# A change to a kernel

A Trainium2 kernel in Tile for eight cores. Each change is traced through the code before it is run; then its result is given, and at the end why.

## The inputs

From the reference program:

~~~python
D_MODEL = 1024
BATCH = 1
SEQ = 256
DEPTH = 1
D_MIX = D_MODEL
N_ATTN_HEADS = 8
ATTN_HEAD_DIM = 64
D_ATTN = N_ATTN_HEADS * ATTN_HEAD_DIM
D_POOL = D_MIX - D_ATTN
POOL_WINDOWS = (2, 4, 8, 16)
N_POOL_GROUPS = len(POOL_WINDOWS)
POOL_GROUP_DIM = D_POOL // N_POOL_GROUPS
D_IN = 3 * D_ATTN + D_POOL
MOBA_BLOCK = 256
MOBA_TOPK = 3
Q_CHUNK = 32
N_MEM = 256
XA_HEADS = 4
XA_HEAD_DIM = D_MODEL // XA_HEADS
D_FF = 2816
MACARON_WEIGHT = 0.5
RMS_EPS = 1e-6
kernel_name = "hybrid_moba_pool_macaron_block"
_drawn_inputs = setup_float32
def setup_float32(seed: int = 0) -> dict:
    key = jax.random.key(0)
    ks = jax.random.split(key, 24)
    def nrm(k, shape, fan_in):
        return jax.random.normal(k, shape, jnp.float32) * fan_in ** -0.5
    def gain(k, shape):
        return 1.0 + 0.1 * jax.random.normal(k, shape, jnp.float32)
    L = DEPTH
    return {
        "x": jax.random.normal(ks[0], (BATCH, SEQ, D_MODEL), jnp.float32),
        "mem": jax.random.normal(ks[1], (BATCH, N_MEM, D_MODEL), jnp.float32),
        "ffn1_pre_g": gain(ks[2], (L, D_MODEL)),
        "ffn1_w_gate": nrm(ks[3], (L, D_MODEL, D_FF), D_MODEL),
        "ffn1_w_up": nrm(ks[4], (L, D_MODEL, D_FF), D_MODEL),
        "ffn1_w_down": nrm(ks[5], (L, D_FF, D_MODEL), D_FF),
        "ffn1_post_g": gain(ks[6], (L, D_MODEL)),
        "mix_pre_g": gain(ks[7], (L, D_MODEL)),
        "w_in": nrm(ks[8], (L, D_MODEL, D_IN), D_MODEL),
        "pool_w": nrm(ks[9], (L, N_POOL_GROUPS, POOL_GROUP_DIM, POOL_GROUP_DIM), POOL_GROUP_DIM),
        "pool_scale": gain(ks[10], (L, D_POOL)),
        "w_out": nrm(ks[11], (L, D_MIX, D_MODEL), D_MIX),
        "mix_post_g": gain(ks[12], (L, D_MODEL)),
        "xa_pre_g": gain(ks[13], (L, D_MODEL)),
        "mem_g": gain(ks[14], (L, D_MODEL)),
        "xa_wq": nrm(ks[15], (L, D_MODEL, XA_HEADS * XA_HEAD_DIM), D_MODEL),
        "xa_wkv": nrm(ks[16], (L, D_MODEL, 2 * XA_HEADS * XA_HEAD_DIM), D_MODEL),
        "xa_wo": nrm(ks[17], (L, XA_HEADS * XA_HEAD_DIM, D_MODEL), XA_HEADS * XA_HEAD_DIM),
        "xa_post_g": gain(ks[18], (L, D_MODEL)),
        "ffn2_pre_g": gain(ks[19], (L, D_MODEL)),
        "ffn2_w_gate": nrm(ks[20], (L, D_MODEL, D_FF), D_MODEL),
        "ffn2_w_up": nrm(ks[21], (L, D_MODEL, D_FF), D_MODEL),
        "ffn2_w_down": nrm(ks[22], (L, D_FF, D_MODEL), D_FF),
        "ffn2_post_g": gain(ks[23], (L, D_MODEL)),
    }
def setup_float32(seed=0):
    import zlib
    import numpy as np
    out = dict(_drawn_inputs(seed))
    spreads = {}
    factors = {}
    for name, (base, spread) in spreads.items():
        noise = np.random.default_rng([zlib.crc32(name.encode()), seed]).standard_normal(out[name].shape)
        drawn = base * np.exp(spread * noise) if base else spread * noise
        out[name] = __import__('jax').numpy.asarray(drawn.astype(out[name].dtype))
    for name, factor in factors.items():
        out[name] = (out[name] * factor).astype(out[name].dtype)
    return out
def setup_inputs():
    return {k: jnp.asarray(v).astype(jnp.bfloat16) for k, v in setup_float32(0).items()}
~~~

## The kernel

This version passes the check below.

~~~python
import numpy as np
import ml_dtypes
import concourse.bass as bass
from concourse import mybir
BF = mybir.dt.bfloat16
F32 = mybir.dt.float32
ALU = mybir.AluOpType
ACT = mybir.ActivationFunctionType
AX = mybir.AxisListType
EPS = 1e-6
C8 = ("core_a", "core_b", "hbm")
C4 = ("core_a", "core_b")
FW = (128, 128, 96)
NH, TW, OW = 2, 128, 16
def input_shard_spec():
    return {
        "ffn1_w_gate": (None, None, C8),
        "ffn1_w_up": (None, None, C8),
        "ffn1_w_down": (None, C8, None),
        "ffn2_w_gate": (None, None, C8),
        "ffn2_w_up": (None, None, C8),
        "ffn2_w_down": (None, C8, None),
        "pool_w": (None, C4, None, "hbm"),
        "pool_scale": (None, C8),
        "xa_wq": (None, None, C4),
        "xa_wo": (None, C4, None),
    }
def _tables():
    s = np.arange(256)[:, None]
    t = np.arange(256)[None, :]
    pool = np.zeros((8, 256, 256), np.float32)
    for c in range(8):
        w = (2, 4, 8, 16)[c // 2]
        inside = (s <= t) & (s > t - w)
        pool[c] = np.where(inside, 1.0 / np.minimum(t + 1, w), 0.0) - (s == t)
    bias = np.zeros((8, 256, 256), np.float32)
    q, k = s, t
    for h in range(8):
        slope = 2.0 ** (-(h + 1))
        bias[h] = np.where(k <= q, -slope * (q - k), -1e30)
    return pool.astype(ml_dtypes.bfloat16), bias.astype(ml_dtypes.bfloat16)
def kernel(tc, ins, outs):
    nc = tc.nc
    V, S, T, G = nc.vector, nc.scalar, nc.tensor, nc.gpsimd
    pool_np, bias_np = _tables()
    pool_tab = nc.inline_tensor(pool_np.reshape(8 * 256, 256), name="pooltab")
    bias_tab = nc.inline_tensor(bias_np.reshape(8 * 256, 256), name="biastab")
    ident_tab = nc.inline_tensor(np.eye(128, dtype=ml_dtypes.bfloat16), name="identtab")
    pid = nc.partition_id()
    SYNC = mybir.DependencyInfo(mybir.DependencyClass.Sync, mybir.DependencyReason.DATA)
    ET = mybir.EngineType
    H = range(2)
    with (
        tc.sbuf_pool(name="w", bufs=1) as wp,
        tc.sbuf_pool(name="a", bufs=1) as ap_,
        tc.sbuf_pool(name="t", bufs=4) as tp,
        tc.psum_pool(name="ps", bufs=1) as pp,
    ):
        def bank(shape, dt=F32):
            return pp.tile(shape, dt, name="bank", tag="bank", bufs=7)
        first = {}
        def mm(tile, out, lhsT, rhs, stop):
            f = first.get(id(tile))
            i = T.matmul(out, lhsT=lhsT, rhs=rhs, start=f is None, stop=stop, skip_group_check=True)
            if f is None:
                first[id(tile)] = (i, tile)
            return i
        def rbuf(name, f, dt=BF):
            return ap_.tile([128, 8, f], dt, name=name)
        bufs = {}
        for h in H:
            for n in ("a2a0", "ag0", "a2a1", "ag2", "a2a3"):
                bufs[n, h] = rbuf(f"{n}_{h}", 128)
            bufs["ago", h] = ap_.tile([64, 8, 256], BF, name=f"ago_{h}")
            for n in ("rb1", "rb3"):
                bufs[n, h] = rbuf(f"{n}_{h}", OW, F32)
        xin = ap_.tile([128, 2, 8, 128], BF, name="xin")
        rin = ap_.tile([128, 2, 8, OW], F32, name="rin")
        for h in H:
            bufs["ag1", h] = xin[:, h]
            bufs["rb2", h] = rin[:, h]
        bufs["a2a2"] = rbuf("a2a2", 128)
        keys = list(bufs)
        def full(b):
            return b if isinstance(b, bass.AP) else b[:]
        trig = {}
        with (
            tc.collective(replica_groups=[list(range(8))], shared_outs=[full(bufs[k]) for k in keys], sems=len(keys)) as cc,
            tc.manual_schedule(engines={ET.PE, ET.DVE, ET.Activation, ET.SP, ET.Pool}),
        ):
            sem = dict(zip(keys, cc.sems))
            def send(key, src, **pattern):
                d = full(bufs[key])
                inc = cc.remote_dma_broadcast_einops(d, src, remote_sem=sem[key], **pattern)
                for i in reversed(nc.cur_bb.bb.instructions):
                    if "Hostgen" in type(i).__name__:
                        trig[key] = i
                        break
                cc.wait_inc(sem[key], inc, acquire=[d])
                return bufs[key]
            def gather(key, src):
                return send(key, src, repeat="R p f -> S p R f")
            def alltoall(key, src):
                return send(key, src, rearrange="R p S f -> S p R f")
            x_tm = wp.tile([128, 2, 1024], BF, name="x_tm")
            ident = wp.tile([128, 128], BF, name="ident")
            g1row = wp.tile([8, 128], BF, name="g1row")
            xo_tm = wp.tile([32, 1024], BF, name="xo_tm")
            S.preload_act_table_set("natural_log_exp_and_others")
            S.dma_start(out=ident[:], in_=ident_tab[:, :])
            S.dma_start(out=g1row[:], in_=ins["ffn1_pre_g"][0].rearrange("(r c) -> r c", r=8))
            xv = ins["x"][0].rearrange("(a p) d -> p a d", p=128)
            for h in H:
                nc.sync.dma_start(out=x_tm[:, h, :], in_=xv[:, h, :])
            zero = wp.tile([128, 512], BF, name="zero")
            V.memset(zero[:], 0.0)
            psrow = wp.tile([1, 128], BF, name="psrow")
            V.memset(psrow[:], 0.0)
            grow = wp.tile([64, 128], BF, name="grow")
            gnames = ["ffn1_post_g", "mix_pre_g", "mix_post_g", "xa_pre_g", "xa_post_g", "ffn2_pre_g", "ffn2_post_g", "mem_g"]
            for i, n in enumerate(gnames):
                G.dma_start(out=grow[8 * i : 8 * i + 8, :], in_=ins[n][0].rearrange("(r c) -> r c", r=8))
            G.dma_start(out=psrow[:, 64:128], in_=ins["pool_scale"][:, :])
            def ld(out, in_, after=None):
                i = nc.sync.dma_start(out=out, in_=in_)
                if after is not None:
                    tc.add_manual_dep(i.ins, after.name, SYNC, reason="pace")
                return i
            def load_gu(n, step, after=None):
                wg = wp.tile([128, 8, 352], BF, name=f"wg{n}")
                wu = wp.tile([128, 8, 352], BF, name=f"wu{n}")
                gv = ins[f"ffn{n}_w_gate"][0].rearrange("(k p) f -> p k f", p=128)
                uv = ins[f"ffn{n}_w_up"][0].rearrange("(k p) f -> p k f", p=128)
                for k in range(0, 8, step):
                    ld(wg[:, k : k + step, :], gv[:, k : k + step, :], after)
                    ld(wu[:, k : k + step, :], uv[:, k : k + step, :], after)
                return wg, wu
            def load_d(n, after=None):
                wd = wp.tile([128, 3, 1024], BF, name=f"wd{n}")
                dv = ins[f"ffn{n}_w_down"][0]
                for i, fw in enumerate(FW):
                    ld(wd[0:fw, i, :], dv[i * 128 : i * 128 + fw, :], after)
                return wd
            wg1, wu1 = load_gu(1, 2)
            wd1 = load_d(1)
            for h in H:
                S.dma_start(out=xo_tm[16 * h : 16 * h + 16, :], in_=ins["x"][0][bass.ds(pid * 16 + h * 128, 16), :])
            wi = ins["w_in"][0].rearrange("(k p) n -> p k n", p=128)
            wqk = wp.tile([128, 8, 128], BF, name="wqk")
            wvp = wp.tile([128, 8, 192], BF, name="wvp")
            ld(wqk[:, :, 0:64], wi[:, :, bass.ds(pid * 64, 64)])
            ld(wqk[:, :, 64:128], wi[:, :, bass.ds(pid * 64 + 512, 64)])
            ld(wvp[:, :, 0:64], wi[:, :, bass.ds(pid * 64 + 1024, 64)])
            ld(wvp[:, :, 64:192], wi[:, :, bass.ds((pid // 2) * 128 + 1536, 128)])
            bias = wp.tile([128, 2, 256], BF, name="bias")
            ptab = wp.tile([128, 2, 256], BF, name="ptab")
            pw = wp.tile([128, 64], BF, name="pw")
            wo1 = wp.tile([128, 1024], BF, name="wo1")
            m_tm = wp.tile([128, 2, 1024], BF, name="m_tm")
            wk_ = wp.tile([128, 8, 256], BF, name="wk_")
            wv_ = wp.tile([128, 8, 256], BF, name="wv_")
            wq = wp.tile([128, 8, 256], BF, name="wq")
            wo = wp.tile([128, 2, 1024], BF, name="wo")
            def load_tabs(after):
                ld(bias[:], bias_tab[bass.ds(pid * 256, 256), :].rearrange("(a p) t -> p a t", p=128), after)
                ld(ptab[:], pool_tab[bass.ds(pid * 256, 256), :].rearrange("(a p) t -> p a t", p=128), after)
                ld(pw[:], ins["pool_w"][0, 0], after)
            def load_wout(after):
                wov = ins["w_out"][0]
                ld(wo1[0:64, :], wov[bass.ds(pid * 64, 64), :], after)
                ld(wo1[64:128, :], wov[bass.ds(pid * 64 + 512, 64), :], after)
            def load_mem(after):
                for a in range(2):
                    ld(m_tm[:, a, :], ins["mem"][0][a * 128 : a * 128 + 128, :], after)
            def load_kv(after):
                kvv = ins["xa_wkv"][0].rearrange("(k p) n -> p k n", p=128)
                for w, off in ((wk_, 0), (wv_, 1024)):
                    for k in (0, 4):
                        ld(w[:, k : k + 4, :], kvv[:, k : k + 4, bass.ds((pid // 2) * 256 + off, 256)], after)
            def load_q(after):
                v = ins["xa_wq"][0].rearrange("(k p) n -> p k n", p=128)
                for k in (0, 4):
                    ld(wq[:, k : k + 4, :], v[:, k : k + 4, :], after)
            def load_o(after):
                for a in range(2):
                    ld(wo[:, a, :], ins["xa_wo"][0][a * 128 : a * 128 + 128, :], after)
            onesm = wp.tile([128, 128], BF, name="onesm")
            V.memset(onesm[:], 1.0 / 1024)
            ones = wp.tile([128, 128], BF, name="ones")
            V.memset(ones[:], 1.0)
            onef = wp.tile([1, 1], F32, name="onef")
            V.memset(onef[:], 1.0)
            epst = wp.tile([128, 2], F32, name="epst")
            V.memset(epst[:, 0:1], EPS)
            V.memset(epst[:, 1:2], 4 * EPS)
            wps = pp.tile([128, 512], F32, name="warm", tag="warm", bufs=1)
            def warm(n, cols=256):
                for _ in range(n):
                    T.matmul(wps[:, 0:cols], lhsT=zero[:, 0:128], rhs=zero[:, 0:cols], start=True, stop=True, skip_group_check=True)
            SETS = {"exp": "natural_log_exp_and_others", "silu": "silu_and_others"}
            tab = {"kind": "exp"}
            def use_table(kind):
                S.preload_act_table_set(SETS[kind])
                tab["kind"] = kind
            def phase(kind, i):
                assert tab["kind"] == kind
            def rsqrt(out, in_, half=False):
                l = tp.tile(list(in_.shape), F32, name="lnt")
                phase("exp", S.activation(l[:], in_, ACT.Ln, scale=4.0 if half else 1.0, bias=epst[:, 1:2] if half else epst[:, 0:1]))
                phase("exp", S.activation(out, l[:], ACT.Exp, scale=-0.5))
            warm(15)
            gps = bank([128, 8], BF)
            T.transpose(gps[:], g1row[:], ident[0:8, 0:8])
            g1 = wp.tile([128, 8], F32, name="g1")
            V.tensor_copy(out=g1[:], in_=gps[:])
            xg = ap_.tile([128, 8, 256], BF, name="xg0")
            for h in H:
                for q in range(2):
                    ps = bank([128, 4, 128], BF)
                    for k in range(4):
                        T.transpose(ps[:, k, :], x_tm[:, h, (4 * q + k) * 128 : (4 * q + k) * 128 + 128], ident[:])
                    for k in range(0, 4, 2):
                        kk = 4 * q + k
                        if h == 0 or k == 2:
                            V.tensor_tensor(xg[:, kk : kk + 2, h * 128 : h * 128 + 128], ps[:, k : k + 2, :], g1[:, kk : kk + 2].unsqueeze(2).to_broadcast([128, 2, 128]), ALU.mult)
                        else:
                            for e in range(2):
                                S.activation(xg[:, kk + e, h * 128 : h * 128 + 128], ps[:, k + e, :], ACT.Copy, scale=g1[:, kk + e : kk + e + 1])
                if h == 0:
                    warm(2)
            warm(1)
            junk = ap_.tile([128, 1024], BF, name="junk")
            dg = ap_.tile([128, 2, 128], BF, name="dg")
            for h in H:
                ss = tp.tile([128, 1], F32, name="ss0")
                S.activation(junk[:], x_tm[:, h, :], ACT.Square, scale=1.0 / 32, accum_out=ss[:])
                r0 = tp.tile([128, 1], F32, name="r0")
                rsqrt(r0[:], ss[:])
                V.tensor_scalar(dg[:, h, :], ident[:], r0[:], None, ALU.mult)
            use_table("silu")
            GI = {n: i for i, n in enumerate(gnames)}
            gt = wp.tile([128, 8, 8], F32, name="gt")
            gg = wp.tile([128, 3, 8], F32, name="gg")
            pscl = wp.tile([128, 1], F32, name="pscl")
            rb0 = ap_.tile([128, 2, 128], F32, name="rb0")
            x0 = ap_.tile([128, 2, 8, OW], F32, name="x0")
            xcur = [x0]
            def gain(n):
                return gt[:, GI[n], :].unsqueeze(2).to_broadcast([128, 8, OW])
            def setup_late():
                ps = bank([128, 256])
                T.matmul(ps[:], lhsT=ones[:], rhs=dg[:].rearrange("p h t -> p (h t)"), start=True, stop=True)
                V.tensor_copy(out=rb0[:].rearrange("p h t -> p (h t)"), in_=ps[:])
                gps = bank([128, 64], BF)
                T.transpose(gps[:], grow[:], ident[0:64, 0:64])
                V.tensor_copy(out=gt[:].rearrange("p a b -> p (a b)"), in_=gps[:])
                gps = bank([128, 1], BF)
                T.transpose(gps[:], psrow[:], ident[0:1, 0:1])
                V.tensor_copy(out=pscl[:], in_=gps[:])
                ps = bank([128, 8, 32], BF)
                for k in range(8):
                    T.transpose(ps[:, k, :], xo_tm[:, k * 128 : k * 128 + 128], ident[0:32, 0:32])
                V.tensor_copy(out=x0[:].rearrange("p h k t -> p k h t"), in_=ps[:].rearrange("p k (h t) -> p k h t", h=2))
                for i in range(3):
                    V.tensor_tensor(gg[:, i, :], gt[:, 2 * i, :], gt[:, 2 * i + 1, :], ALU.mult)
            def gate_up(accs, i, u, k, rhs, wg, wu, n):
                fw = FW[i]
                mm(accs[i], accs[i][0:fw, :, u, :], (wg, wu)[u][:, k, i * 128 : i * 128 + fw],
                   rhs if n == 128 else rhs.rearrange("p (h t) -> p h t", h=2), k == 7)
            class Hid:
                def __init__(s, n, h, acc, rb):
                    s.t = ap_.tile([128, 3, TW], BF, name=f"hid{n}_{h}")
                    s.acc, s.rb, s.gu, s.sg = acc, rb, {}, {}
                def a(s, i):
                    fw = FW[i]
                    s.gu[i] = tp.tile([128, 2, TW], BF, name="gu")
                    V.tensor_tensor(s.gu[i][0:fw], s.acc(i)[0:fw], s.rb[0:fw].unsqueeze(1).to_broadcast([fw, 2, TW]), ALU.mult)
                    s.sg[i] = tp.tile([128, TW], BF, name="sg")
                    phase("silu", S.activation(s.sg[i][0:fw], s.gu[i][0:fw, 0, :], ACT.Silu))
                def b(s, i):
                    fw = FW[i]
                    V.tensor_tensor(s.t[0:fw, i, :], s.sg[i][0:fw], s.gu[i][0:fw, 1, :], ALU.mult)
            class Part:
                def __init__(s, name, key):
                    s.key = key
                    s.t = ap_.tile([128, 8, 8, OW], BF, name=f"part{name}")
                    s.ps = [bank([128, 4, TW]) for _ in range(2)]
                def mm(s, lhs, rhs, last):
                    for k in range(8):
                        mm(s.ps[k // 4], s.ps[k // 4][:, k % 4, :], lhs(k), rhs, last)
                def evac(s, q):
                    o = s.t[:, :, 4 * q : 4 * q + 4, :].rearrange("p s k t -> p k s t")
                    i_ = s.ps[q][:].rearrange("p k (s t) -> p k s t", s=8)
                    if q:
                        V.tensor_copy(out=o, in_=i_)
                    else:
                        S.activation(o, i_, ACT.Copy)
                def send(s):
                    s.r = alltoall(s.key, s.t[:].rearrange("p s k t -> p s (k t)"))
            def down(p, hid, wd, i):
                p.mm(lambda k: wd[0 : FW[i], i, k * 128 : k * 128 + 128], hid.t[0 : FW[i], i, :], i == 2)
            def tokstat(sq):
                sp = bank([128, OW])
                for k in range(8):
                    T.matmul(sp[:], lhsT=onesm[:], rhs=sq[:, k, :], start=k == 0, stop=k == 7)
                return sp
            def bc(r):
                return r[:].unsqueeze(1).to_broadcast([128, 8, OW])
            xnext = {}
            class Post:
                def __init__(s, n, h, half, gpost, gnext):
                    s.n, s.h, s.half, s.gpost, s.gnext = n, h, half, gpost, gnext
                    s.x = xcur[n][:, h]
                    if h == 0:
                        xcur.append(ap_.tile([128, 2, 8, OW], F32, name=f"x{n + 1}"))
                    s.xn = xcur[n + 1][:, h]
                def pre(s):
                    s.xgn = tp.tile([128, 8, OW], F32, name="xgn")
                    V.tensor_tensor(s.xgn[:], s.x, gain(s.gnext), ALU.mult)
                def p1(s, d, rs=range(8)):
                    s.ps = bank([128, 8, OW])
                    for r in rs:
                        T.matmul(s.ps[:].rearrange("p k t -> p (k t)"), lhsT=ident[:], rhs=d[:, r, :], start=r == rs[0], stop=r == rs[-1])
                    s.sq = tp.tile([128, 8, OW], BF, name="sq")
                    S.activation(s.sq[:], s.ps[:], ACT.Square)
                def p2(s):
                    s.sp = tokstat(s.sq)
                    s.a = tp.tile([128, 8, OW], F32, name="pa")
                    s.rf = tp.tile([128, OW], F32, name="rf")
                    if s.gnext is not None:
                        s.an = tp.tile([128, 8, OW], F32, name="pan")
                        V.tensor_tensor(s.an[:], s.ps[:], gg[:, s.n, :].unsqueeze(2).to_broadcast([128, 8, OW]), ALU.mult)
                    V.tensor_tensor(s.a[:], s.ps[:], gain(s.gpost), ALU.mult)
                    rsqrt(s.rf[:], s.sp[:], s.half)
                def final(s):
                    V.tensor_tensor(s.a[:], s.a[:], bc(s.rf), ALU.mult)
                    xo = ap_.tile([128, 2, OW, 4], BF, name=f"xo{s.h}")
                    V.tensor_tensor(xo[:].rearrange("p e t k -> p k e t"), s.a[:].rearrange("p (k e) t -> p k e t", e=2), s.x.rearrange("p (k e) t -> p k e t", e=2), ALU.add)
                    ps = bank([64, 2, 128], BF)
                    for e in range(2):
                        T.transpose(ps[:, e, :], xo[:, e].rearrange("p t k -> p (t k)"), ident[:])
                    ot = ap_.tile([64, 256], BF, name=f"ot{s.h}")
                    V.tensor_copy(out=ot[:], in_=ps[:].rearrange("p e d -> p (e d)"))
                    s.o = gather(("ago", s.h), ot[:])
                def p3(s):
                    V.tensor_tensor(s.an[:], s.an[:], bc(s.rf), ALU.mult)
                    xgo = ap_.tile([128, OW, 8], BF, name=f"xgo{s.n}_{s.h}")
                    V.tensor_tensor(xgo[:].rearrange("p t k -> p k t"), s.an[:], s.xgn[:], ALU.add)
                    gather((f"ag{s.n}", s.h), xgo[:].rearrange("p t k -> p (t k)"))
                def p4(s):
                    V.tensor_tensor(s.a[:], s.a[:], bc(s.rf), ALU.mult)
                    V.tensor_tensor(s.xn, s.a[:], s.x, ALU.add)
                    s.sq2 = tp.tile([128, 8, OW], BF, name="sq2")
                    S.activation(s.sq2[:], s.xn, ACT.Square)
                def p5(s):
                    sp2 = tokstat(s.sq2)
                    rb = ap_.tile([128, OW], F32, name=f"rbo{s.n + 1}_{s.h}")
                    rsqrt(rb[:], sp2[:])
                    gather((f"rb{s.n + 1}", s.h), rb[:])
            def posts(n, ra, rb_, half, gpost, gnext, w, f):
                A, B = Post(n, 0, half, gpost, gnext), Post(n, 1, half, gpost, gnext)
                A.pre(); B.pre()
                A.p1(*ra); f(w[0]); A.p2(); f(w[1]); B.p1(*rb_); f(w[2]); A.p3(); B.p2(); f(w[3]); A.p4(); B.p3()
                A.p5(); f(w[4]); B.p4(); f(w[5]); B.p5()
            def gk(key):
                d = bufs[key][:].rearrange("p r (t k) -> p (r t) k", k=8)
                return lambda k: d[:, :, k]
            mT = ap_.tile([128, 8, 256], BF, name="mT")
            xkT = ap_.tile([128, 2, 256], BF, name="xkT")
            xv_ = ap_.tile([128, 2, 256], BF, name="xv_")
            rm = ap_.tile([128, 2], F32, name="rm")
            dgm = ap_.tile([128, 2, 128], BF, name="dgm")
            rmb = ap_.tile([128, 256], F32, name="rmb")
            sm = ap_.tile([128, 2], F32, name="sm")
            def mem_sq(a):
                S.activation(junk[:], m_tm[:, a, :], ACT.Square, scale=1.0 / 32, accum_out=sm[:, a : a + 1])
            def mem_r():
                rsqrt(rm[:], sm[:])
                for a in range(2):
                    V.tensor_scalar(dgm[:, a, :], ident[:], rm[:, a : a + 1], None, ALU.mult)
            def mem_rb():
                ps = bank([128, 256])
                T.matmul(ps[:], lhsT=ones[:], rhs=dgm[:].rearrange("p h t -> p (h t)"), start=True, stop=True)
                V.tensor_copy(out=rmb[:], in_=ps[:])
            def mem_T(a, q):
                ps = bank([128, 4, 128], BF)
                for k in range(4):
                    T.transpose(ps[:, k, :], m_tm[:, a, (4 * q + k) * 128 : (4 * q + k) * 128 + 128], ident[:])
                for k in range(0, 4, 2):
                    kk = 4 * q + k
                    V.tensor_tensor(mT[:, kk : kk + 2, a * 128 : a * 128 + 128], ps[:, k : k + 2, :],
                                    gt[:, GI["mem_g"], kk : kk + 2].unsqueeze(2).to_broadcast([128, 2, 128]), ALU.mult)
            def kv_steps():
                ps = bank([128, 2, 256])
                for dc in range(2):
                    for k in range(8):
                        mm(ps, ps[:, dc, :], wk_[:, k, dc * 128 : dc * 128 + 128], mT[:, k, :], k == 7)
                        if (dc, k) == (1, 7):
                            V.tensor_tensor(xkT[:], ps[:], rmb[:].unsqueeze(1).to_broadcast([128, 2, 256]), ALU.mult)
                        yield
                ps = bank([128, 2, 256])
                for mc in range(2):
                    for k in range(8):
                        mm(ps, ps[:, mc, :], mT[:, k, mc * 128 : mc * 128 + 128], wv_[:, k, :], k == 7)
                        if k == 7:
                            S.activation(xv_[:, mc, :], ps[:, mc, :], ACT.Copy, scale=rm[:, mc : mc + 1])
                        yield
            kv = kv_steps()
            def fill(n):
                for i in range(n):
                    if next(kv, 0) == 0:
                        warm(n - i)
                        break
            kT = ap_.tile([64, 256], BF, name="kT")
            vp = ap_.tile([128, 2, 192], BF, name="vp")
            mixo = [ap_.tile([128, TW], BF, name=f"mixo{h}") for h in H]
            class Mix:
                def __init__(s, h):
                    s.h = h
                    s.rhs = gk(("ag0", h))
                    s.rb = bufs["rb1", h][:].rearrange("p r t -> p (r t)")
                def qk(s):
                    h = s.h
                    aqk = bank([128, TW])
                    for k in range(8):
                        T.matmul(aqk[:], lhsT=wqk[:, k, :], rhs=s.rhs(k), start=k == 0, stop=k == 7)
                    s.qT = tp.tile([64, TW], BF, name="qT")
                    V.tensor_tensor(kT[:, h * TW : h * TW + TW], aqk[64:128, :], s.rb[64:128, :], ALU.mult)
                    V.scalar_tensor_tensor(s.qT[:], aqk[0:64, :], 0.125, s.rb[0:64, :], ALU.mult, ALU.mult)
                def vp(s):
                    h = s.h
                    avp = bank([128, 192])
                    for k in range(8):
                        T.matmul(avp[:], lhsT=s.rhs(k), rhs=wvp[:, k, :], start=k == 0, stop=k == 7)
                    rp = bank([128, 1])
                    T.matmul(rp[:], lhsT=s.rb[0:1, :], rhs=onef[:], start=True, stop=True)
                    rc = tp.tile([128, 1], F32, name="rc")
                    V.tensor_copy(out=rc[:], in_=rp[:])
                    S.activation(vp[:, h, :], avp[:], ACT.Copy, scale=rc[:])
                def score(s):
                    h, n = s.h, TW * (s.h + 1)
                    sps = bank([128, 256])
                    T.matmul(sps[:, 0:n], lhsT=s.qT[:], rhs=kT[:, 0:n], start=True, stop=True)
                    s.sc = tp.tile([128, 256], F32, name="sc")
                    V.tensor_tensor(s.sc[:, 0:n], sps[:, 0:n], bias[:, h, 0:n], ALU.add)
                    s.mx = tp.tile([128, 1], F32, name="mx")
                    V.tensor_reduce(s.mx[:], s.sc[:, 0:n], AX.X, ALU.max, negate=True)
                def soft(s):
                    n = TW * (s.h + 1)
                    ex = tp.tile([128, 256], BF, name="ex")
                    zz = tp.tile([128, 1], F32, name="zz")
                    phase("exp", S.activation(ex[:, 0:n], s.sc[:, 0:n], ACT.Exp, bias=s.mx[:], accum_out=zz[:]))
                    rz = tp.tile([128, 1], F32, name="rz")
                    V.reciprocal(rz[:], zz[:])
                    s.pr = tp.tile([128, 256], BF, name="pr")
                    V.tensor_scalar(s.pr[:, 0:n], ex[:, 0:n], rz[:], None, ALU.mult)
                def av(s):
                    h = s.h
                    ptp = bank([128, 2, 128], BF)
                    for b in range(h + 1):
                        T.transpose(ptp[:, b, :], s.pr[:, b * 128 : b * 128 + 128], ident[:])
                    pT = tp.tile([128, 2, 128], BF, name="pT")
                    V.tensor_copy(out=pT[:, 0 : h + 1, :], in_=ptp[:, 0 : h + 1, :])
                    s.pT = pT
                def o(s):
                    h = s.h
                    ops_ = bank([64, TW])
                    for b in range(h + 1):
                        T.matmul(ops_[:], lhsT=vp[:, b, 0:64], rhs=s.pT[:, b, :], start=b == 0, stop=b == h)
                    S.activation(mixo[h][0:64, :], ops_[:], ACT.Copy)
                def pool1(s):
                    h = s.h
                    dps = bank([128, TW])
                    for b in range(h + 1):
                        T.matmul(dps[:], lhsT=vp[:, b, 64:192], rhs=ptab[:, b, h * TW : h * TW + TW], start=b == 0, stop=b == h)
                    s.dT = tp.tile([128, TW], BF, name="dT")
                    S.activation(s.dT[:], dps[:], ACT.Copy)
                def pool2(s):
                    yps = bank([128, TW])
                    T.matmul(yps[64:128, :], lhsT=pw[:], rhs=s.dT[:], start=True, stop=True)
                    S.activation(mixo[s.h][64:128, :], yps[64:128, :], ACT.Copy, scale=pscl[64:128, :])
                def out(s):
                    s.p = Part(f"m{s.h}", ("a2a1", s.h))
                    s.p.mm(lambda k: wo1[:, k * 128 : k * 128 + 128], mixo[s.h][:], True)
                    s.p.evac(0)
                    s.p.evac(1)
                    s.p.send()
            def cross():
                j = pid % 2
                xh = ap_.tile([128, 128, 8], BF, name="xh")
                V.tensor_copy(out=xh[:].rearrange("p t k -> p (t k)").unsqueeze(1),
                              in_=xin[:, bass.ds(j, 1), :, :].rearrange("p j r f -> p j (r f)"))
                rh = ap_.tile([128, 128], F32, name="rh")
                aq = bank([128, 2, 128])
                for k in range(8):
                    for dc in range(2):
                        mm(aq, aq[:, dc, :], wq[:, k, dc * 128 : dc * 128 + 128], xh[:, :, k], k == 7)
                V.tensor_copy(out=rh[:].unsqueeze(1), in_=rin[:, bass.ds(j, 1), :, :].rearrange("p j r t -> p j (r t)"))
                xq = ap_.tile([128, 2, 128], BF, name="xq")
                V.scalar_tensor_tensor(xq[:], aq[:], 1.0 / 16, rh[:].unsqueeze(1).to_broadcast([128, 2, 128]), ALU.mult, ALU.mult)
                warm(2)
                sps = bank([128, 256])
                for dc in range(2):
                    T.matmul(sps[:], lhsT=xq[:, dc, :], rhs=xkT[:, dc, :], start=dc == 0, stop=dc == 1)
                mx = tp.tile([128, 1], F32, name="mx")
                V.tensor_reduce(mx[:], sps[:], AX.X, ALU.max, negate=True)
                ex = tp.tile([128, 256], BF, name="ex")
                zz = tp.tile([128, 1], F32, name="zz")
                phase("exp", S.activation(ex[:], sps[:], ACT.Exp, bias=mx[:], accum_out=zz[:]))
                rz = tp.tile([128, 1], F32, name="rz")
                V.reciprocal(rz[:], zz[:])
                pr = tp.tile([128, 256], BF, name="pr")
                V.tensor_scalar(pr[:], ex[:], rz[:], None, ALU.mult)
                warm(8)
                ptp = bank([128, 2, 128], BF)
                for b in range(2):
                    T.transpose(ptp[:, b, :], pr[:, b * 128 : b * 128 + 128], ident[:])
                pT = tp.tile([128, 2, 128], BF, name="pT")
                V.tensor_copy(out=pT[:], in_=ptp[:])
                ops_ = bank([128, 2, 128])
                for dc in range(2):
                    for mc in range(2):
                        mm(ops_, ops_[:, dc, :], xv_[:, mc, dc * 128 : dc * 128 + 128], pT[:, mc, :], mc == 1)
                oT = ap_.tile([128, 2, 128], BF, name="oT")
                S.activation(oT[:, 0], ops_[:, 0], ACT.Copy)
                V.tensor_copy(out=oT[:, 1], in_=ops_[:, 1])
                warm(1)
                p = Part("x", "a2a2")
                for i in range(2):
                    p.mm(lambda k: wo[:, i, k * 128 : k * 128 + 128], oT[:, i, :], i == 1)
                p.evac(0)
                p.evac(1)
                p.send()
                return p.r
            def store(h, o):
                nc.sync.dma_start(out=outs[0][0, h * 128 : h * 128 + 128, :].rearrange("(r t) (k d) -> (t k) r d", r=8, k=4), in_=o[:])
            load_tabs(None)
            accs = [bank([128, 2, 2, TW]) for _ in FW]
            for k in range(8):
                for i in range(3):
                    for u in range(2):
                        gate_up(accs, i, u, k, xg[:, k, :], wg1, wu1, 256)
                if k == 5:
                    setup_late()
            A, B = (Hid(1, h, (lambda i, h=h: accs[i][:, h]), rb0[:, h]) for h in H)
            A.a(0); A.a(1); A.a(2); A.b(0); A.b(1); A.b(2)
            warm(3)
            PA = Part("f1_0", ("a2a0", 0))
            for i in range(3):
                down(PA, A, wd1, i)
            B.a(0); B.a(1); B.a(2); B.b(0)
            PA.evac(0); PA.evac(1); PA.send()
            B.b(1); B.b(2)
            use_table("exp")
            PB = Part("f1_1", ("a2a0", 1))
            for i in range(3):
                down(PB, B, wd1, i)
            PB.evac(0); PB.evac(1); PB.send()
            warm(6)
            load_wout(trig["a2a0", 0])
            load_mem(trig["a2a0", 0])
            posts(0, (PA.r,), (PB.r,), True, "ffn1_post_g", "mix_pre_g", (1, 2, 2, 2, 2, 2), warm)
            mem_sq(0); mem_sq(1); mem_r()
            load_kv(trig["rb1", 1])
            load_q(trig["rb1", 1])
            load_o(trig["rb1", 1])
            wg2, wu2 = load_gu(2, 2, trig["rb1", 1])
            mem_T(0, 0); mem_T(0, 1); mem_T(1, 0)
            A, B = Mix(0), Mix(1)
            A.qk(); A.vp(); A.score(); A.pool1(); A.soft(); A.pool2()
            B.qk(); A.av(); B.vp(); B.score(); A.o(); B.pool1(); A.out(); B.soft(); B.pool2()
            mem_T(1, 1); mem_rb()
            B.av(); fill(2); B.o(); fill(2); B.out()
            wd2 = load_d(2, trig["a2a1", 1])
            fill(4)
            posts(1, (A.p.r,), (B.p.r,), False, "mix_post_g", "xa_pre_g", (2, 3, 2, 2, 3, 3), fill)
            fill(12)
            xr = cross()
            warm(10)
            A, B = (Post(2, h, False, "xa_post_g", "ffn2_pre_g") for h in H)
            A.pre(); B.pre()
            A.p1(xr, range(0, 8, 2)); B.p1(xr, range(1, 8, 2)); warm(1)
            A.p2(); B.p2(); warm(3)
            A.p3(); B.p3(); A.p4(); B.p4(); warm(3); A.p5(); B.p5()
            use_table("silu")
            warm(3)
            hs = []
            for h in H:
                rhs = gk(("ag2", h))
                acc2 = [bank([128, 1, 2, TW]) for _ in FW]
                hs.append(Hid(2, h, (lambda i, a=acc2: a[i][:, 0]), bufs["rb3", h][:].rearrange("p r t -> p (r t)")))
                for i in range(3):
                    for u in range(2):
                        for k in range(8):
                            gate_up(acc2, i, u, k, rhs(k), wg2, wu2, 128)
                    hs[h].a(i)
                    if i:
                        hs[h].b(i - 1)
                hs[h].b(2)
            P = [Part(f"f2_{h}", ("a2a3", h)) for h in H]
            for i in range(3):
                down(P[0], hs[0], wd2, i)
            P[0].evac(0); P[0].evac(1); P[0].send()
            use_table("exp")
            for i in range(3):
                down(P[1], hs[1], wd2, i)
            P[1].evac(0); P[1].evac(1); P[1].send()
            warm(5)
            A, B = (Post(3, h, True, "ffn2_post_g", None) for h in H)
            A.p1(P[0].r); warm(1); A.p2(); B.p1(P[1].r); A.final(); B.p2(); B.final()
            store(0, A.o)
            store(1, B.o)
~~~

## The check

Each version is built for the chip and then run in the instruction-level simulator with its race detector on. The run must end, and the outputs must be finite and agree with the reference within bounds. A version can fail by a data race, a semaphore race, a deadlock, NaN or inf, wrong values, a read of memory that it has not written, or a refusal by the build. The simulator fills memory that was never written with NaN and refuses most reads of bytes that still belong to an earlier tile. Tile gives a tile its slot at its first write; tiles of one tag take their slots in the order in which the code first writes them, while other ready work may be reordered; a deadlock over slots is found when the kernel is built.

## Change 1, to the kernel above

~~~diff
--- before.py
+++ after.py
@@ -145,13 +145,6 @@
             wd1 = load_d(1)
             for h in H:
                 S.dma_start(out=xo_tm[16 * h : 16 * h + 16, :], in_=ins["x"][0][bass.ds(pid * 16 + h * 128, 16), :])
-            wi = ins["w_in"][0].rearrange("(k p) n -> p k n", p=128)
-            wqk = wp.tile([128, 8, 128], BF, name="wqk")
-            wvp = wp.tile([128, 8, 192], BF, name="wvp")
-            ld(wqk[:, :, 0:64], wi[:, :, bass.ds(pid * 64, 64)])
-            ld(wqk[:, :, 64:128], wi[:, :, bass.ds(pid * 64 + 512, 64)])
-            ld(wvp[:, :, 0:64], wi[:, :, bass.ds(pid * 64 + 1024, 64)])
-            ld(wvp[:, :, 64:192], wi[:, :, bass.ds((pid // 2) * 128 + 1536, 128)])
             bias = wp.tile([128, 2, 256], BF, name="bias")
             ptab = wp.tile([128, 2, 256], BF, name="ptab")
             pw = wp.tile([128, 64], BF, name="pw")
@@ -184,6 +177,15 @@
             def load_o(after):
                 for a in range(2):
                     ld(wo[:, a, :], ins["xa_wo"][0][a * 128 : a * 128 + 128, :], after)
+            load_mem(None)
+            wi = ins["w_in"][0].rearrange("(k p) n -> p k n", p=128)
+            wqk = wp.tile([128, 8, 128], BF, name="wqk")
+            wvp = wp.tile([128, 8, 192], BF, name="wvp")
+            ld(wqk[:, :, 0:64], wi[:, :, bass.ds(pid * 64, 64)])
+            ld(wqk[:, :, 64:128], wi[:, :, bass.ds(pid * 64 + 512, 64)])
+            ld(wvp[:, :, 0:64], wi[:, :, bass.ds(pid * 64 + 1024, 64)])
+            ld(wvp[:, :, 64:192], wi[:, :, bass.ds((pid // 2) * 128 + 1536, 128)])
+            load_tabs(None)
             onesm = wp.tile([128, 128], BF, name="onesm")
             V.memset(onesm[:], 1.0 / 1024)
             ones = wp.tile([128, 128], BF, name="ones")
@@ -288,15 +290,24 @@
                 def mm(s, lhs, rhs, last):
                     for k in range(8):
                         mm(s.ps[k // 4], s.ps[k // 4][:, k % 4, :], lhs(k), rhs, last)
-                def evac(s, q):
-                    o = s.t[:, :, 4 * q : 4 * q + 4, :].rearrange("p s k t -> p k s t")
-                    i_ = s.ps[q][:].rearrange("p k (s t) -> p k s t", s=8)
-                    if q:
+                def mmq(s, lhs, rhs, n):
+                    for q in range(2):
+                        for i in range(n):
+                            for k in range(4 * q, 4 * q + 4):
+                                mm(s.ps[q], s.ps[q][:, k % 4, :], lhs(i, k), rhs(i), i == n - 1)
+                        s.evac(q, 0, 2, V)
+                        s.evac(q, 2, 4, S)
+                def evac(s, q, a=0, b=4, e=None):
+                    o = s.t[:, :, 4 * q + a : 4 * q + b, :].rearrange("p s k t -> p k s t")
+                    i_ = s.ps[q][:, a:b].rearrange("p k (s t) -> p k s t", s=8)
+                    if e is V or (e is None and q):
                         V.tensor_copy(out=o, in_=i_)
                     else:
                         S.activation(o, i_, ACT.Copy)
                 def send(s):
                     s.r = alltoall(s.key, s.t[:].rearrange("p s k t -> p s (k t)"))
+            def downq(p, hid, wd):
+                p.mmq(lambda i, k: wd[0 : FW[i], i, k * 128 : k * 128 + 128], lambda i: hid.t[0 : FW[i], i, :], 3)
             def down(p, hid, wd, i):
                 p.mm(lambda k: wd[0 : FW[i], i, k * 128 : k * 128 + 128], hid.t[0 : FW[i], i, :], i == 2)
             def tokstat(sq):
@@ -386,7 +397,11 @@
                 ps = bank([128, 4, 128], BF)
                 for k in range(4):
                     T.transpose(ps[:, k, :], m_tm[:, a, (4 * q + k) * 128 : (4 * q + k) * 128 + 128], ident[:])
-                for k in range(0, 4, 2):
+                mps[a, q] = ps
+            mps = {}
+            def mem_ev(a, q, ks=(0, 2)):
+                ps = mps[a, q]
+                for k in ks:
                     kk = 4 * q + k
                     V.tensor_tensor(mT[:, kk : kk + 2, a * 128 : a * 128 + 128], ps[:, k : k + 2, :],
                                     gt[:, GI["mem_g"], kk : kk + 2].unsqueeze(2).to_broadcast([128, 2, 128]), ALU.mult)
@@ -424,6 +439,9 @@
                     aqk = bank([128, TW])
                     for k in range(8):
                         T.matmul(aqk[:], lhsT=wqk[:, k, :], rhs=s.rhs(k), start=k == 0, stop=k == 7)
+                    s.aqk = aqk
+                def qk_ev(s):
+                    h, aqk = s.h, s.aqk
                     s.qT = tp.tile([64, TW], BF, name="qT")
                     V.tensor_tensor(kT[:, h * TW : h * TW + TW], aqk[64:128, :], s.rb[64:128, :], ALU.mult)
                     V.scalar_tensor_tensor(s.qT[:], aqk[0:64, :], 0.125, s.rb[0:64, :], ALU.mult, ALU.mult)
@@ -432,6 +450,9 @@
                     avp = bank([128, 192])
                     for k in range(8):
                         T.matmul(avp[:], lhsT=s.rhs(k), rhs=wvp[:, k, :], start=k == 0, stop=k == 7)
+                    s.avp = avp
+                def vp_ev(s):
+                    h, avp = s.h, s.avp
                     rp = bank([128, 1])
                     T.matmul(rp[:], lhsT=s.rb[0:1, :], rhs=onef[:], start=True, stop=True)
                     rc = tp.tile([128, 1], F32, name="rc")
@@ -481,9 +502,7 @@
                     S.activation(mixo[s.h][64:128, :], yps[64:128, :], ACT.Copy, scale=pscl[64:128, :])
                 def out(s):
                     s.p = Part(f"m{s.h}", ("a2a1", s.h))
-                    s.p.mm(lambda k: wo1[:, k * 128 : k * 128 + 128], mixo[s.h][:], True)
-                    s.p.evac(0)
-                    s.p.evac(1)
+                    s.p.mmq(lambda i, k: wo1[:, k * 128 : k * 128 + 128], lambda i: mixo[s.h][:], 1)
                     s.p.send()
             def cross():
                 j = pid % 2
@@ -526,15 +545,11 @@
                 V.tensor_copy(out=oT[:, 1], in_=ops_[:, 1])
                 warm(1)
                 p = Part("x", "a2a2")
-                for i in range(2):
-                    p.mm(lambda k: wo[:, i, k * 128 : k * 128 + 128], oT[:, i, :], i == 1)
-                p.evac(0)
-                p.evac(1)
+                p.mmq(lambda i, k: wo[:, i, k * 128 : k * 128 + 128], lambda i: oT[:, i, :], 2)
                 p.send()
                 return p.r
             def store(h, o):
                 nc.sync.dma_start(out=outs[0][0, h * 128 : h * 128 + 128, :].rearrange("(r t) (k d) -> (t k) r d", r=8, k=4), in_=o[:])
-            load_tabs(None)
             accs = [bank([128, 2, 2, TW]) for _ in FW]
             for k in range(8):
                 for i in range(3):
@@ -548,33 +563,42 @@
             PA = Part("f1_0", ("a2a0", 0))
             for i in range(3):
                 down(PA, A, wd1, i)
-            B.a(0); B.a(1); B.a(2); B.b(0)
+            B.a(0); B.a(1); B.a(2); B.b(0); B.b(1); B.b(2)
             PA.evac(0); PA.evac(1); PA.send()
-            B.b(1); B.b(2)
             use_table("exp")
             PB = Part("f1_1", ("a2a0", 1))
-            for i in range(3):
-                down(PB, B, wd1, i)
-            PB.evac(0); PB.evac(1); PB.send()
-            warm(6)
+            downq(PB, B, wd1)
+            PB.send()
             load_wout(trig["a2a0", 0])
-            load_mem(trig["a2a0", 0])
-            posts(0, (PA.r,), (PB.r,), True, "ffn1_post_g", "mix_pre_g", (1, 2, 2, 2, 2, 2), warm)
-            mem_sq(0); mem_sq(1); mem_r()
-            load_kv(trig["rb1", 1])
-            load_q(trig["rb1", 1])
-            load_o(trig["rb1", 1])
-            wg2, wu2 = load_gu(2, 2, trig["rb1", 1])
+            MA, MB = Mix(0), Mix(1)
+            A, B = (Post(0, h, True, "ffn1_post_g", "mix_pre_g") for h in H)
             mem_T(0, 0); mem_T(0, 1); mem_T(1, 0)
-            A, B = Mix(0), Mix(1)
-            A.qk(); A.vp(); A.score(); A.pool1(); A.soft(); A.pool2()
-            B.qk(); A.av(); B.vp(); B.score(); A.o(); B.pool1(); A.out(); B.soft(); B.pool2()
-            mem_T(1, 1); mem_rb()
-            B.av(); fill(2); B.o(); fill(2); B.out()
+            A.pre(); B.pre()
+            mem_sq(0)
+            mem_ev(0, 0)
+            warm(2)
+            A.p1(PA.r); warm(1); A.p2(); warm(2)
+            mem_ev(0, 1, (0,))
+            B.p1(PB.r); warm(2); A.p3(); B.p2(); warm(2); A.p4(); B.p3(); A.p5(); warm(1)
+            B.p4()
+            MA.qk(); B.p5(); MA.vp()
+            load_kv(trig["ag0", 1])
+            load_q(trig["ag0", 1])
+            mem_T(1, 1)
+            mem_sq(1); mem_r()
+            mem_ev(0, 1, (2,)); mem_ev(1, 0)
+            MB.qk(); MA.qk_ev(); MA.score(); MA.vp_ev(); MB.vp(); MA.soft(); MA.pool1(); MB.qk_ev(); MB.score(); MB.vp_ev(); MA.pool2()
+            MA.av(); warm(1); MA.o(); MB.pool1(); MB.soft(); MA.out(); MB.pool2()
+            load_o(trig["a2a1", 0])
+            MB.av(); fill(2); MB.o(); fill(2); MB.out()
+            mem_ev(1, 1); mem_rb()
+            wg2, wu2 = load_gu(2, 2, trig["a2a1", 1])
             wd2 = load_d(2, trig["a2a1", 1])
-            fill(4)
-            posts(1, (A.p.r,), (B.p.r,), False, "mix_post_g", "xa_pre_g", (2, 3, 2, 2, 3, 3), fill)
-            fill(12)
+            fill(2)
+            A, B = (Post(1, h, False, "mix_post_g", "xa_pre_g") for h in H)
+            A.pre(); B.pre()
+            A.p1(MA.p.r); fill(2); A.p2(); fill(3); B.p1(MB.p.r); fill(2); A.p3(); B.p2(); fill(2); A.p4(); B.p3(); A.p5(); fill(3); B.p4(); fill(2); B.p5()
+            fill(10)
             xr = cross()
             warm(10)
             A, B = (Post(2, h, False, "xa_post_g", "ffn2_pre_g") for h in H)
@@ -598,13 +622,11 @@
                         hs[h].b(i - 1)
                 hs[h].b(2)
             P = [Part(f"f2_{h}", ("a2a3", h)) for h in H]
-            for i in range(3):
-                down(P[0], hs[0], wd2, i)
-            P[0].evac(0); P[0].evac(1); P[0].send()
+            downq(P[0], hs[0], wd2)
+            P[0].send()
             use_table("exp")
-            for i in range(3):
-                down(P[1], hs[1], wd2, i)
-            P[1].evac(0); P[1].evac(1); P[1].send()
+            downq(P[1], hs[1], wd2)
+            P[1].send()
             warm(5)
             A, B = (Post(3, h, True, "ffn2_post_g", None) for h in H)
             A.p1(P[0].r); warm(1); A.p2(); B.p1(P[1].r); A.final(); B.p2(); B.final()
~~~

### Trace

1. The hunks, in order.
 - The `wi`, `wqk`, `wvp` loads move below the `load_*` definitions, between `load_mem(None)` and `load_tabs(None)`. Both calls are now unpaced, and all of it is on `nc.sync`.
 - `Part` gains `mmq`. `evac` takes a k-range and an engine, so each bank of `s.ps` is evacuated in two halves by V and S. `downq` is new.
 - `mem_T` keeps only the transposes and leaves the bank in `mps`. `mem_ev` does the scaling into `mT`.
 - `Mix.qk` and `Mix.vp` are split into a matmul part and `qk_ev` / `vp_ev`; their banks live longer.
 - `Mix.out`, `cross` and the ffn2 down projections use `mmq`.
 - The main sequence is rewritten: `posts` is inlined, loads are paced by other triggers, and the `fill` counts change.

2. Moved loads. `m_tm`, `bias`, `ptab` and `pw` are created above the functions that fill them. `wqk` and `wvp` are written by the same four DMAs before `MA.qk()`. No consumer loses its writer. The later pace keys are `trig["ag0", 1]` (set in `B.p3()`), `trig["a2a1", 0]` (set in `MA.out()`) and `trig["a2a1", 1]` (set in `MB.out()`). Each is set before the `load_*` call that looks it up, so there is no KeyError. Could SP block itself? `load_wout` waits for a2a0, which needs only ffn1 data. `load_o` waits for `MA.out()`, which needs `wo1`, queued ahead of it. `wk_` and `wv_` are also ahead of it. No cycle.

3. `mmq`. For q=0, i=0, k=0 the first write of `s.ps[0]` has start=True and clears the bank's bits. k=1..3 have start=False and fall on clear bits, so they overwrite, as the Trainium skill's PSUM page states. i=1 and i=2 then add. For q=1 the second bank begins anew with its own entry in `first`. With n=1 (`Mix.out`) every column is written once. The sums are right.

4. `evac(q, 0, 2, V)` and `evac(q, 2, 4, S)`. Source `[128, 2, 128]` becomes `[128, 2, 8, 16]`, the destination slice has the same shape, and the two halves of `s.t` are disjoint. Do V and S reading one bank at once collide? The skill's PSUM page says that a ScalarE read beside a VectorE read of one bank and quadrant raises the error. Tile's bank tracker, however, serializes two engines on one bank within a tensor, and both reads are of the one tile `s.ps[q]`. That closes it.

5. Bank slots: seven. After `downq(PB)` the two PB banks have evacuations already issued. The three `mem_T` calls hold 3; `mem_ev(0, 0)` drops this to 2. `A.p1` makes 3 and `tokstat` 4; B behaves alike. `MA.qk` and `MA.vp` with `mps[0,1]` and `mps[1,0]` make 4, plus one passing `tokstat` for `B.p5`. `mem_T(1, 1)` makes 5. `mem_ev(0, 1, (2,))` and `mem_ev(1, 0)` bring 3. `MB.qk` makes 4, `MA.qk_ev` 3, the score bank 4, and `rp` in `vp_ev` 4. By `MA.out` there remain `mps[1,1]`, two Part banks and short-lived ones, then the kv bank. The count never reaches 8, so no slot wait closes on itself.

6. `mT` against `fill`. The first `fill` calls come before `mem_ev(1, 1)`. Do they read columns not yet written? `fill(2)` twice gives kv steps dc=0, k=0..3, reading `mT[:, 0..3, :]`. Those come from `mem_ev(0, 0)` and `mem_ev(1, 0)`, both earlier. `mem_ev(1, 1)` writes k=4..7 of a=1, and the next `fill(2)` reads k=4 and 5, after it. For a=0, k=4,5 come from `mem_ev(0, 1, (0,))` and k=6,7 from `mem_ev(0, 1, (2,))`. `rmb` is written by `mem_rb()` before step 16 needs it. This closes.

7. Does `fill` run the generator to its end? `kv_steps` yields 2×8 = 16 times for `xkT` and 2×8 = 16 times for `xv_`, so 32 steps. Each `next` issues one matmul, then yields.
 - Old counts: 2+2+4, then 2+3+2+2+3+3 = 15, then 12. The total is 35, so all 32 ran and the remainder became `warm`.
 - New counts: 2+2+2 = 6. The inlined line has `fill(2)`, `fill(3)`, `fill(2)`, `fill(2)`, `fill(3)`, `fill(2)` = 14, giving 20. Then `fill(10)` gives 30.
 
 No later line calls `fill` or `next(kv, ...)`; `cross()` uses only `warm`.

8. What the missing two are. Step 16 ends dc=1, k=7 and writes `xkT`. Steps 17 to 24 are mc=0, k=0..7; step 24 issues `S.activation(xv_[:, 0, :], ...)`. Steps 25 to 30 are mc=1, k=0..5. Steps 31 and 32, k=6 and k=7, never run. The evacuation `S.activation(xv_[:, mc, :], ps[:, mc, :], ...)` sits under `if k == 7`, so for mc=1 it is never emitted.

9. Who else writes `xv_[:, 1, :]`? `xv_` is its own tile in a `bufs=1` pool and has no memset; step 24's half is the only write. `cross()` then issues `mm(ops_, ops_[:, dc, :], xv_[:, mc, dc * 128 : ...], pT[:, mc, :], mc == 1)` with mc=1, reading `xv_[:, 1, 0:128]` and `xv_[:, 1, 128:256]`. These bytes have no writer on any core. The unfinished kv bank has only matmuls as accessors, so its slot is still released and no hang precedes this.

10. Remaining places. `B.b(1)` and `B.b(2)` precede `use_table("exp")`, and all of ffn1's Silu calls are before it. `qk_ev` reads `rb1` from the gathers of `A.p5` and `B.p5`, issued earlier. `kT` and `vp` halves are written before the `score`, `o` and `pool1` that read them: `MB.pool1` follows `MB.vp_ev`. In `P[0]`, `downq` reads `hid.t` after `hs[h].b(2)`. Nothing there fails sooner.

11. Weighing. The bank sharing and the slot count close. The short `fill` total is certain on every schedule and core: half of `xv_` is read in `cross()` without ever being written. The forecast is a read of never-written memory. NaN in the attention output would be the same fault seen one step later.

Verdict before the run: it reads memory that it has not written, or goes out of bounds (chance of passing: 3 in 100).

### Result

The version read memory that it had not written, or went out of bounds.

~~~text
concourse.bass_interp.WorkerFailure: Worker process crashed during simulation: 3 (exit code 1), 5 (exit code 1), 6 (exit code 1), 7 (exit code 1), 8 (exit code 1)
Worker 3 raised RuntimeError: Attempt to read data for sbuf tensor xv__283 (id: 67) accessed memory that's uninitialized
(The other workers' errors are in this exception's `raised`, and on stderr.)
~~~

## Trying a fix

Steps 7 to 9 found this. Worker 3's `xv__283` is the tile `xv_`; `xv_[:, 1, :]` has no writer because the fills stop at 30 of 32 steps. A repair must supply two more: `fill(12)` before `cross()` keeps every earlier interleaving.

~~~diff
--- before.py
+++ after.py
@@ -599,5 +599,5 @@
             A.pre(); B.pre()
             A.p1(MA.p.r); fill(2); A.p2(); fill(3); B.p1(MB.p.r); fill(2); A.p3(); B.p2(); fill(2); A.p4(); B.p3(); A.p5(); fill(3); B.p4(); fill(2); B.p5()
-            fill(10)
+            fill(12)
             xr = cross()
             warm(10)
~~~

The total becomes 6 + 14 + 12 = 32, so the last step issues the matmul with mc=1, k=7 and the activation that writes the second half of `xv_` before `cross()` reads it. The kv bank now also waits for that activation, whose inputs `rm` and the finished sums come earlier, so the seven slots should suffice. What remains is a fault in the reordered loads, sends or the cross attention onwards that the crash hid. Chance of passing: 90 in 100.

The patched version passed the check.

The run confirms that with 32 advances, 6 + 14 + 12, the check passes; the patched version was not run on a chip. The patch cures the fault, since the missing matmuls and their evacuation are now emitted, and of the change it takes back only the cut from `fill(12)` to `fill(10)`. The total is exactly 32, without the slack of the earlier 35, so shortening any `fill` would bring the fault back. The change's reordered hunks were run only together.

## Why change 1 failed

The deciding rule is the checker's: a plain matmul's read of SBUF bytes never written is refused. Before the change, the `fill` counts came to 8 + 15 + 12 = 35, above the 32 yields, so every step of `kv_steps` was emitted before `cross()`.

By the code, a chip would be harmed too: the missing instruction is absent from the program, so half of the memory values would be whatever SBUF held (not run).

The trace in hindsight. Steps 7 to 9 decided it, and their counts of 35, 30 and 32 recount correctly.

Step 1 is too broad in "each bank of `s.ps` is evacuated in two halves by V and S": `PA.evac(0)` and `PA.evac(1)` keep the defaults and still evacuate whole banks, one by S and one by V. The verdict does not rest on it.

Step 9 is false in "The unfinished kv bank has only matmuls as accessors": both halves of `xv_` come from one `ps` tile, and the `S.activation(xv_[:, 0, :], ...)` that step 8 places at step 24 reads it. The conclusion stands, because the slot is released after that read and the matmuls that were traced. The doubt over slots is settled by the runs: the failing version was built and reached the simulator, and the patched version passed to the end.

To carry over. When a change retunes calls that advance a Python generator which emits instructions, add up the advances against its yields and check that every write it guards is emitted before the first reader.
